# A change to a kernel

A Trainium2 kernel in raw Bass. Each change is traced through the code before it is run; then its result is given, and at the end why.

## The inputs

From the reference program:

~~~python
D_MODEL = 1024
BATCH = 1
SEQ = 512
DEPTH = 2
CHUNK = 64
N_A_LAYERS = DEPTH // 2
N_B_LAYERS = DEPTH - N_A_LAYERS
A_HEADS = 8
A_KEY_DIM = 128
A_VAL_DIM = D_MODEL // A_HEADS
A_FORGET_DIM = A_HEADS * A_KEY_DIM
A_IN_DIM = 2 * A_FORGET_DIM + 2 * D_MODEL
B_HEADS = 16
B_HEAD_DIM = D_MODEL // B_HEADS
B_DIM = B_HEADS * B_HEAD_DIM
B_PAST_CHUNKS = 8
B_BAND = (B_PAST_CHUNKS + 1) * CHUNK
REL_CLIP = 256
N_REL = REL_CLIP + CHUNK
FFN_DIM = -(-8 * D_MODEL // (3 * 256)) * 256
NORM_EPS = 1e-6
N_MOD = 6
MASK_VALUE = -1e30
MIN_FORGET = 1e-30
DEPTH_2 = 1
D_INNER = D_MODEL
M_WIDTH = D_INNER // 2
M_HEADS = 4
M_HEAD_DIM = M_WIDTH // M_HEADS
H_WIDTH = D_INNER - M_WIDTH
H_GROUPS = 8
HYENA_ORDER = 2
N_DIR = 2
CHUNK_2 = 128
FILTER_EMB = 33
FILTER_HIDDEN = 64
N_SIN = 3
DECAY_TARGET = 1e-2
FAST_DECAY_PCT = 0.3
SLOW_DECAY_PCT = 1.5
D_FF = 4 * D_MODEL
N_GATE = 2 * N_DIR * M_HEADS
EPS = 1e-6
OFF_MQ = 0
OFF_MK = OFF_MQ + M_WIDTH
OFF_HV = OFF_MK + M_WIDTH
def setup_inputs(seed=0):
    out = dict(first_inputs(seed))
    for name, value in second_inputs(seed + 1).items():
        if name != "x":
            out[name + "_2"] = value
    return out
def setup_inputs(seed=0):
    import zlib
    import numpy as np
    out = dict(_drawn_inputs(seed))
    spreads = {}
    factors = {'norm_mix': 6.774,
     'norm_ffn': 4.657,
     'a_out_norm': 7.838,
     'kv_norm': 8.0,
     'b_rel_bias': 2.927}
    for name, (base, spread) in spreads.items():
        noise = np.random.default_rng([zlib.crc32(name.encode()), seed]).standard_normal(out[name].shape)
        drawn = base * np.exp(spread * noise) if base else spread * noise
        out[name] = __import__('jax').numpy.asarray(drawn.astype(out[name].dtype))
    for name, factor in factors.items():
        out[name] = (out[name] * factor).astype(out[name].dtype)
    return out
~~~

## The kernel

This version passes the check below. Parts that the changes do not touch are left out, as marked.

~~~python
import math
from contextlib import ExitStack
import concourse.bass as bass
from concourse import mybir
F32 = mybir.dt.float32
F32R = mybir.dt.float32r
I8 = mybir.dt.int8
ALU = mybir.AluOpType
ACT = mybir.ActivationFunctionType
AX = mybir.AxisListType
P = 128
SEQ = 512
D = 1024
KC = D // P
TB = SEQ // P
SLOT = 2048
A_HEADS = 8
B_HEADS = 16
HD = D // B_HEADS
REL_CLIP = 256
CHUNK = 64
FFN = 2816
M_HEADS = 4
HW = 512
D_FF = 4 * D
FH = 64
FE = 33
NLEV = 7
EPS = 1e-6
MIN_FORGET = 1e-30
MASK_VALUE = -1e30
TWO_PI = 2 * math.pi
TWO_PI_HI = 6.28125
ROUND = 1.5 * 2.0**23
VEC_ORDER = [("c", 8), ("mod_b0", 48), ("kv_mod_b", 16), ("mod_b1", 48), ("norm_mix0", 8), ("norm_mix1", 8),
             ("norm_ffn0", 8), ("norm_ffn1", 8), ("kv_norm", 8), ("final_norm", 8), ("pre2", 8), ("post2", 8),
             ("mlp_pre2", 8), ("mlp_post2", 8), ("a_lb", 8), ("a_out_norm", 1), ("conv_w", 60), ("conv_b", 20),
             ("mlstm_norm", 4), ("hyena_norm", 4), ("filt_b", 3), ("filt_fr", 3), ("b_gates", 1)]
VEC = {}
_at = 0
for _n, _w in VEC_ORDER:
    VEC[_n] = (_at, _at + _w)
    _at += _w
NVEC = _at
FFN_CH = FFN // P
MLP_CH = D_FF // P
FFN_G = FFN_CH // 2
MLP_G = MLP_CH // 2
M_DIRECT = 8
M_HOOKED = 12
M_POOLED = M_DIRECT + M_HOOKED
M_STEPPED = [1, 3, 5, 7, *range(M_DIRECT, M_POOLED)]
def plan_stream():
    s = []
    def w(label, n, mods=0):
        for i in range(n):
            s.append(("W", label, i))
            s.extend([("M",)] * mods)
    def one(label, i, mods=0):
        s.append(("W", label, i))
        s.extend([("M",)] * mods)
    s.extend([("M",)] * M_DIRECT)
    for i in range(4):
        one("spec", i)
    for idx, (label, i) in enumerate(A_SLOTS):
        one(label, i, 1 if 1 <= idx <= M_HOOKED else 0)
    w("wo0", 4)
    left = [32]
    def ffn(layer):
        def put(label, i):
            m = min(left[0], 2 if label == "fi" and i == 1 else 1) if layer == "0" else 0
            left[0] -= m
            one(label + layer, i, m)
        for g in range(FFN_G + 1):
            if g < FFN_G:
                put("fi", 2 * g)
                put("fi", 2 * g + 1)
            if g:
                put("fo", g - 1)
    ffn("0")
    w("kk", 4, 1)
    for x in ("vv", "qq", "wo1"):
        w(x, 4)
    ffn("1")
    w("mgate", 1)
    w("mqk", 4)
    w("mv", 2)
    w("mo", 2)
    w("h2", 6)
    w("dft", 8)
    w("wo2", 4)
    for g in range(MLP_G + 1):
        if g < MLP_G:
            one("mi", g)
        if g:
            one("mout", g - 1)
    return s
A_SLOTS = [("p0", 0), ("p0", 1), ("v0", 0), ("v0", 1), ("p0", 2), ("g0", 0), ("p0", 3), ("p0", 4), ("v0", 2), ("v0", 3),
           ("p0", 5), ("p0", 6), ("g0", 1), ("p0", 7), ("g0", 2), ("g0", 3)]
HOOKS = 8
PAIR_STEPS = 10
HEAD_START = [16, 35, 46, 58, 70, 90, 101, 114, 125]
def plan_heads():
    at = {}
    for h in range(A_HEADS):
        first, gap = HEAD_START[h], HEAD_START[h + 1] - HEAD_START[h]
        for i in range(PAIR_STEPS + 1):
            at.setdefault(first + i * gap // (PAIR_STEPS + 1), []).append(("pair", h, i) if i < PAIR_STEPS else ("out", h, 0))
        out = first + PAIR_STEPS * gap // (PAIR_STEPS + 1)
        for later, kind in ((2, "columns"), (3, "diagonal"), (4, "spread"), (6, "result")):
            at.setdefault(out + later, []).append((kind, h, 0))
    return at
A_EVENTS = plan_heads()
A_PLACES = HOOKS * len(A_SLOTS)
A_LATE = [e for x in sorted(A_EVENTS) if x >= A_PLACES for e in A_EVENTS[x]]
def events_at(idx, hook):
    return A_EVENTS.get(idx * HOOKS + hook, [])
STREAM = plan_stream()
W_AT, W_LIST, M_BEFORE = {}, [], []
for _s in STREAM:
    if _s[0] == "W":
        W_AT[_s[1:]] = len(W_LIST)
        W_LIST.append(_s[1:])
    else:
        M_BEFORE.append(len(W_LIST))
W_STREAM = [s for s, item in enumerate(STREAM) if item[0] == "W"]
M_STREAM = [s for s, item in enumerate(STREAM) if item[0] == "M"]
NW = len(W_LIST)
NM = len(M_BEFORE)
NVMOD = NM // 4
(SH1_0, SC1_0, G1_0, SH2_0, SC2_0, G2_0, KSH, KSC, SH1_1, SC1_1, G1_1, SH2_1, SC2_1, G2_1) = range(14)
SCALES = {SC1_0: (0, "norm_mix0"), SC2_0: (1, "norm_ffn0"), KSC: (2, "kv_norm"), SC1_1: (3, "norm_mix1"), SC2_1: (4, "norm_ffn1")}
MODS_MIX0, MODS_FFN0, MODS_OUT0, MODS_KV, MODS_ALL = range(5)
MOD_POINTS = [(M_DIRECT, 2), (M_POOLED, 5), (24, 6), (52, 13), (NM, NVMOD)]
assert sum(b <= W_AT[("fo0", 0)] - 1 for b in M_BEFORE) == 24
assert sum(b <= W_AT[("kk", 0)] for b in M_BEFORE) == 52
def plan_outputs():
    first, ready, frees, used = {}, [], [], {}
    count = {"act": 0, "dve": 0}
    events = [0]
    def out(label, n, who, share=1, slots=()):
        first.setdefault(label, len(ready))
        for i in range(n):
            if i % share == 0:
                count[who] += 1
            frees.append((who, count[who]))
            events[0] += 1
            ready.append(events[0])
            if slots and (i + 1) % (n // len(slots)) == 0:
                used[W_AT[slots[(i + 1) // (n // len(slots)) - 1]]] = events[0]
    def part(slot):
        events[0] += 1
        used[W_AT[slot]] = events[0]
    out("filt", 3, "dve")
    for o in (0, 1):
        out(f"taps{o}", 2 * TB, "dve")
        out(f"spec{o}", 4, "act", slots=[("spec", 2 * o)])
        out(f"spec{o}", 5, "act", slots=[("spec", 2 * o + 1)])
    for label, i in A_SLOTS:
        if label == "p0":
            out(f"zf{i}", 1, "act")
            out(f"q{i}", 1, "act", slots=[(label, i)])
        elif label == "g0":
            out(f"g{i}", 2, "act", slots=[(label, i)])
        elif i % 2 == 0:
            part((label, i))
        else:
            out(f"v{i // 2}", 4, "act", slots=[(label, i)])
    out("wo0", 8, "dve", slots=[("wo0", i) for i in range(4)])
    def ffn(layer):
        for g in range(FFN_G + 1):
            if g < FFN_G:
                for i in (2 * g, 2 * g + 1):
                    out(f"fi{layer}_{i}", 2, "dve", 2, [(f"fi{layer}", i)])
            if g:
                out(f"fo{layer}_{g - 1}", 8, "dve", 1, [(f"fo{layer}", g - 1)])
    ffn("0")
    out("kk", 8, "act", slots=[("kk", i) for i in range(4)])
    for i in (0, 1):
        part(("vv", 2 * i))
        out(f"vv{i}", 4, "act", slots=[("vv", 2 * i + 1)])
    out("qq", 8, "act", slots=[("qq", i) for i in range(4)])
    out("wo1", 8, "dve", slots=[("wo1", i) for i in range(4)])
    ffn("1")
    out("mgate", 1, "act", slots=[("mgate", 0)])
# ... lines 186 to 203 left out
FIRST, READY, FREES, USED = plan_outputs()
GRAM_PER_HEAD = 11
def gram_free(j):
    h, i = divmod(j, GRAM_PER_HEAD)
    return ("dve", NLEV * h + i + 1) if i < NLEV else ("act", (GRAM_PER_HEAD - NLEV) * h + i - NLEV + 1)
NORM = {"mix0": 0, "ffn0": 9, "kv": 10, "ffn1": 11, "final": 12, "pre2": 13, "post2": 14, "mlp_pre2": 15, "mlp_post2": 16}
MAIN = {"mix0": 0, "ffn0": 1, "kv": 2, "ffn1": 3, "final": 4, "pre2": 5, "post2": 6, "mlp_pre2": 7, "mlp_post2": 8}
U_SPEC, U_MIX0, U_YA, U_FFN0, U_KV, U_MIX1, U_O, U_FFN1, U_PRE2 = 0, 8, 16, 24, 32, 40, 48, 56, 64
U_Y = [72, 80]
U_MIX2, U_MLP = 88, 96
G_SPEC, G_FFN0, G_FFN1 = 0, 8, 8 + FFN_CH
G_Z = [8 + 2 * FFN_CH, 12 + 2 * FFN_CH]
G_MLP = 16 + 2 * FFN_CH
NG = 4
MRING = 6
FROM_NORM = {"mix0": 0, "ffn0": 8, "kv": 16, "mix1": 24, "ffn1": 32, "pre2": 40, "mlp_pre2": 48}
def build(nc, A, stop=None):
    hi_ring, raw_ring = 2, 3
    ctx = ExitStack()
    with ctx:
        def sb(name, shape, dt=F32):
            return ctx.enter_context(nc.sbuf_tensor(name, shape, dt))
        def sem(name):
            return ctx.enter_context(nc.semaphore(name))
        bank = [ctx.enter_context(nc.psum_tensor(f"bank{i}", [P, SEQ], F32)) for i in range(8)]
# ... lines 229 to 235 left out
        H = sb("H", [P, KC, SEQ])
# ... lines 237 to 256 left out
        class Arena:
            def __init__(self, at=0):
                self.at = at
            def __call__(self, words):
                a = self.at
                self.at += words
                assert self.at <= pool_words, self.at
                return pool[:, a:a + words]
        def view(ap, *dims):
            letters = "abcd"[:len(dims)]
            return ap.rearrange(f"p ({' '.join(letters)}) -> p {' '.join(letters)}", **dict(zip(letters, dims)))
# ... lines 268 to 338 left out
        spec_dram = nc.dram_tensor("spectra", (2, 2, TB, P, HW), F32).ap()
# ... lines 340 to 354 left out
        n_col, n_root, n_diag, n_bc = (sem(x) for x in ("n_col", "n_root", "n_diag", "n_bc"))
        u_t, u_h, u_l = sem("u_t"), sem("u_h"), sem("u_l")
        g_h, g_l = sem("g_h"), sem("g_l")
        vlink, plink = sem("vlink"), sem("plink")
# ... lines 359 to 378 left out
        def vcol(name, i=0):
            return vec[:, VEC[name][0] + i:VEC[name][0] + i + 1]
        def vcols(name):
            return vec[:, VEC[name][0]:VEC[name][1]]
        def mcol(v, c):
            return modc[:, v * KC + c:v * KC + c + 1]
        def summed(m):
            return (m_hooked, M_STEPPED.index(m) + 1) if m < M_POOLED else (m_pooled, m - M_POOLED + 1)
        def free_of(n):
            who, value = FREES[n]
            return free[who], value
        def used(label, i):
            return USED[W_AT[(label, i)]]
        def released(n):
            names = {v: k for k, v in NORM.items()}
            if n not in names:
                return a_yd, n
            name = names[n]
            if name in ("final", "post2"):
                return h_upd, 8 if name == "final" else 16
            return u_t, FROM_NORM["mix1" if name == "kv" else name] + 8
        def finished(name, c):
            first = {"ffn0": "wo0", "kv": f"fo0_{FFN_G - 1}", "ffn1": "wo1", "final": f"fo1_{FFN_G - 1}", "post2": "wo2",
                     "mlp_post2": f"mout{MLP_G - 1}"}
            if name == "mix0":
                return x_in, 16
            if name in ("pre2", "mlp_pre2"):
                return h_upd, (0 if name == "pre2" else 8) + c + 1
            return free_of(FIRST[first[name]] + c)
        def left_half(ap, m):
            return ap.rearrange("p (n two m) -> p n two m", two=2, m=m)[:, :, 0, :]
        def right_half(ap, m):
            return ap.rearrange("p (n two m) -> p n two m", two=2, m=m)[:, :, 1, :]
        @block.sync
        def _(sp):
            sp.dma_start(vec[:, :], A["vec"]).then_inc(vec_in, 16)
            sp.dma_start(f_w1[0:FE, :], A["filt_w1"]).then_inc(filt_in, 16)
            sp.dma_start(f_z[0:FE, :], A["filt_z"]).then_inc(filt_in, 16)
            sp.dma_start(f_w2[0:FH, :, :], A["filt_w23"]).then_inc(filt_in, 16)
            where = []
            w = m = 0
            for s, item in enumerate(STREAM):
                if s >= raw_ring:
                    kind, n = where[s - raw_ring]
                    if kind == "W":
                        sp.wait_ge(lo_done, n + 1)
                    elif n < M_DIRECT and n not in M_STEPPED:
                        sp.wait_ge(mod_sum, n + 1)
                    else:
                        sp.wait_ge(*summed(n))
                if item[0] == "W":
                    src = A["wts"][W_SOURCE[w]]
                    where.append(("W", w))
                    w += 1
                else:
                    src = A["wts"][M_SOURCE + m]
                    where.append(("M", m))
                    m += 1
                sp.dma_start(raw[s % raw_ring][:, :], src).then_inc(raw_in[s % raw_ring], 16)
            sp.wait_ge(h_upd, 24)
            sp.dma_start(A["out"].rearrange("(c p) t -> p c t", p=P), H[:, :, :]).then_inc(out_done, 16)
            sp.wait_ge(out_done, 16)
        @block.gpsimd
        def _(pl):
            links = [0]
            def link(ins):
                ins.then_inc(plink, 1)
                links[0] += 1
                pl.wait_ge(plink, links[0])
            def sum_mods():
                pl.wait_ge(u_l, U_FFN0 + KC)
                for m in range(M_POOLED, NM):
                    s = M_STREAM[m]
                    src = raw[s % raw_ring]
                    pl.wait_ge(raw_in[s % raw_ring], 16 * (s // raw_ring + 1))
                    chunks = src[:, :].rearrange("p (k c) -> p k c", k=KC)
                    link(pl.tensor_tensor(chunks, chunks, cact[:, :].unsqueeze(2).broadcast_to((P, KC, 256)), ALU.mult))
                    link(pl.tensor_tensor(src[:, 0:1024], src[:, 0:1024], src[:, 1024:2048], ALU.add))
                    link(pl.tensor_tensor(src[:, 0:512], src[:, 0:512], src[:, 512:1024], ALU.add))
                    if m >= MRING:
                        pl.wait_ge(mod_sum, m - MRING + 1)
                    pl.tensor_tensor(macc[:, m % MRING, :], src[:, 0:256], src[:, 256:512], ALU.add).then_inc(m_pooled, 1)
            pl.memset(zcol[:, 0:1], 0.0).then_inc(const_ready, 1)
            pl.memset(zcol[:, 1:2], EPS).then_inc(const_ready, 1)
            pl.memset(onec[:, :], 1.0).then_inc(const_ready, 1)
            pl.memset(ones[:, :], 1.0).then_inc(const_ready, 1)
            pl.dma_start(f_w4[0:FH, :], A["filt_w4"]).then_inc(taps_in, 16)
            pl.dma_start(win, A["window"]).then_inc(taps_in, 16)
            pl.dma_start(f_bias[0:1, :], A["filt_bias"]).then_inc(taps_in, 16)
            pl.dma_start(ident[:, :], A["ident"]).then_inc(taps_in, 16)
            pl.dma_start(masks, A["masks"]).then_inc(mask_in, 16)
            pl.wait_ge(mask_in, 16)
            pl.tensor_copy(a_mask, masks.rearrange("p (l t) -> p l t", l=NLEV)).then_inc(mask_ready, 1)
            sum_mods()
            pl.wait_ge(*finished("kv", KC - 1))
            for h in range(B_HEADS + 1):
                if h < B_HEADS:
                    if h >= 2:
                        pl.wait_ge(at_sc, 4 * (h - 1))
                    pl.dma_start(b_T[:, h % 2, :], A["rel"][h]).then_inc(rel_in[h % 2], 16)
                if h:
                    g = h - 1
                    pl.wait_ge(rel_in[g % 2], 16 * (g // 2 + 1))
                    pl.memset(b_T[0:CHUNK, g % 2, SEQ - CHUNK:SEQ], MASK_VALUE).then_inc(rel_ready, 1)
            pl.wait_ge(*finished("final", KC - 1))
            pl.dma_start(m_tri, A["tri"]).then_inc(m_in, 16)
            pl.dma_start(m_sel[0:M_HEADS, :, :], A["sel"]).then_inc(m_in, 16)
            pl.wait_ge(m_in, 32)
            def mask_of(h):
                for d in range(2):
                    pl.wait_ge(ml_w, 2 * h + d + 1)
                    for i in range(TB):
                        c = m_off[d][i] + (0 if d == 0 else i * P)
                        w = m_w[:, 2 * (h % 2) + d, c:c + P]
                        last = pl.tensor_tensor(w, w, m_tri[:, d, :], ALU.mult)
                    last.then_inc(ml_m, 1)
            mask_of(0)
            for h in range(M_HEADS):
                pl.wait_ge(ml_p, 8 * (h + 1))
                if h:
                    pl.wait_ge(ml_den, h)
                for d in range(2):
                    blocks = [m_w[:, 2 * (h % 2) + d, m_off[d][i]:] for i in range(TB)]
# ... lines 502 to 523 left out
        def _(pe):
            events = [0]
            def three(out, lh, ll, rh, rl, start, stop):
                pe.matmul(out, lh, rh, start=start, stop=False, skip_group_check=True)
                pe.matmul(out, lh, rl, start=False, stop=False, skip_group_check=True)
                return pe.matmul(out, ll, rh, start=False, stop=stop, skip_group_check=True)
            def complete(mm, n=None, slot=None):
                mm.then_inc(product, 1)
                events[0] += 1
                assert n is None or READY[n] == events[0], (n, READY[n], events[0])
                assert slot is None or USED[slot] == events[0], (slot, USED[slot], events[0])
            def claim(n):
                if n >= 4:
                    pe.wait_ge(*free_of(n - 4))
                return bank[n % 4]
            def weights(label, i):
                w = W_AT[(label, i)]
                pe.wait_ge(lo_done, w + 1)
                return w, w_hi[w % hi_ring], w_lo[w % hi_ring]
            def mods(w):
                for m in range(M_DIRECT, NM):
                    if M_BEFORE[m] == w:
                        for sums, vectors in MOD_POINTS:
                            if sums == m:
                                pe.wait_ge(mod_col, vectors)
                        mod_columns(m)
            def mod_columns(m):
                pe.wait_ge(*summed(m))
                for j in range(2):
                    mm = pe.matmul(bank[7][:, 2 * m + j:2 * m + j + 1],
                                   macc[:, m % MRING, j * P:(j + 1) * P], onec[:, :], start=True, stop=True)
                mm.then_inc(mod_sum, 1)
            def direct_mod(m):
                s = M_STREAM[m]
                src = raw[s % raw_ring]
                pe.wait_ge(cact_ready, 1)
                pe.wait_ge(raw_in[s % raw_ring], 16 * (s // raw_ring + 1))
                for j in range(2):
                    for k in range(KC):
                        c = k * 256 + j * P
                        mm = pe.matmul(bank[7][:, 2 * m + j:2 * m + j + 1], src[:, c:c + P], cact[:, k:k + 1],
                                       start=(k == 0), stop=(k == KC - 1))
                mm.then_inc(mod_sum, 1)
            def wait_u(count):
                pe.wait_ge(u_l, count)
            def slot_std(label, i, first, count, nout=2, hook=None):
                w, hi, lo = weights(label, i)
# ... lines 571 to 582 left out
            def slot_tok(label, i, first, count, hook=None):
                w, hi, lo = weights(label, i)
                for kk in range(4):
                    k = 4 * (i % 2) + kk
                    wait_u(count + k + 1)
                    for j in range(4):
# ... lines 589 to 592 left out
                        if k == KC - 1:
                            complete(mm, first + j, w if j == 3 else None)
                        elif kk == 3 and j == 3:
                            complete(mm, slot=w)
                        if hook and j % 2:
                            hook(2 * kk + j // 2)
                mods(w)
            def slot_four(label, i, first, hi_src, lo_src, ready, start=True, stop=True):
# ... lines 601 to 604 left out
                for k in range(4):
                    pe.wait_ge(*ready(k))
                    for j in range(4):
                        c = k * 512 + j * P
                        mm = three(bank[(first + j) % 4][:, :], hi[:, c:c + P], lo[:, c:c + P], hi_src[:, k, :], lo_src[:, k, :],
                                   start and k == 0, stop and k == 3)
                        if k == 3 and stop:
                            complete(mm, first + j, w if j == 3 and i >= 0 else None)
                        elif k == 3 and j == 3:
                            complete(mm, slot=w)
                mods(w)
            def slot_out(label, g, first, gcount):
                w, hi, lo = weights(label, g)
                for j in range(8):
                    b = claim(first + j)
                    for k in range(2):
                        pe.wait_ge(g_l, gcount + 2 * g + k + 1)
                        c = k * D + j * P
                        r = (2 * g + k + gcount) % NG
                        mm = three(b[:, :], hi[:, c:c + P], lo[:, c:c + P], g_hi[:, r, :], g_lo[:, r, :], k == 0, k == 1)
                    complete(mm, first + j, w if j == 7 else None)
                mods(w)
            def norm_cols(n, src):
                for j in range(TB):
                    mm = pe.matmul(bank[6][:, j:j + 1], src[:, j * P:(j + 1) * P], onec[:, :], start=True, stop=True)
                mm.then_inc(n_col, 1)
            def norm_bc(n):
                pe.wait_ge(n_diag, n + 1)
                pe.matmul(bank[6][:, :], ones[:, :], diag[:, :, :], start=True, stop=True).then_inc(n_bc, 1)
            def norm(name):
                n = NORM[name]
                pe.wait_ge(sq_add, 8 * (MAIN[name] + 1))
                if n:
                    pe.wait_ge(*released(n - 1))
                norm_cols(n, ssum)
                norm_bc(n)
# ... lines 641 to 655 left out
            for o in (0, 1):
                for t in range(TB):
                    for d in (0, 1):
# ... lines 659 to 661 left out
                        complete(pe.matmul(b[:, :], f_h[0:FH, 2, t * P:(t + 1) * P], f_w4[0:FH, c:c + HW], start=True, stop=True), n)
                    if o == 0 and t == 0:
                        mod_columns(5)
                    if o == 0 and t == 1:
                        direct_mod(6)
                    if o == 0 and t == 2:
                        mod_columns(7)
                first = FIRST[f"spec{o}"]
                sums = (g_hi, g_lo) if o == 0 else (u_hi[:, 4:8, :], u_lo[:, 4:8, :])
                difs = (u_hi[:, 0:4, :], u_lo[:, 0:4, :]) if o == 0 else (g_hi, g_lo)
                slot_four("spec", 2 * o, first, *sums,
                          (lambda k: (g_l, k + 1)) if o == 0 else (lambda k: (u_l, 4 + k + 1)))
                if o == 0:
                    pe.wait_ge(sq_add, 8)
                    norm_cols(0, ssum)
                w, hi, lo = weights("spec", 2 * o + 1)
                for j in range(5):
                    b = claim(first + 4 + j)
                    sh, sl = difs if j else sums
                    for k in range(4):
                        pe.wait_ge(*((u_l, k + 1) if o == 0 else (g_l, 4 + k + 1)))
                        c = k * 512 + max(j - 1, 0) * P
                        mm = three(b[:, :], hi[:, c:c + P], lo[:, c:c + P], sh[:, k, :], sl[:, k, :], k == 0, k == 3)
# ... lines 685 to 688 left out
            def gram_bank(j):
                if j >= 2:
                    who, value = gram_free(j - 2)
                    pe.wait_ge(gfree[who], value)
                return bank[4 + j % 2]
# ... lines 694 to 736 left out
            def head_cols(h):
                pe.wait_ge(gfree["act"], 4 * (h + 1))
                pe.wait_ge(*released(h))
                norm_cols(1 + h, sq[h % 2])
            def do(events):
                for kind, h, step in events:
                    if kind == "pair":
                        pairs(h, step)
                    elif kind == "out":
                        head_out(h)
                    elif kind == "columns":
                        head_cols(h)
                    elif kind == "spread":
                        norm_bc(1 + h)
            for idx, (label, i) in enumerate(A_SLOTS):
                def hook(k, idx=idx):
                    do(events_at(idx, k))
# ... lines 754 to 760 left out
            for i in range(4):
                slot_std("wo0", i, FIRST["wo0"] + 2 * i, U_YA)
            def ffn(layer, ucount, gcount):
                for g in range(FFN_G + 1):
                    if g < FFN_G:
                        for i in (2 * g, 2 * g + 1):
                            slot_std(f"fi{layer}", i, FIRST[f"fi{layer}_{i}"], ucount)
                    if g:
                        slot_out(f"fo{layer}", g - 1, FIRST[f"fo{layer}_{g - 1}"], gcount)
            norm("ffn0")
            ffn("0", U_FFN0, G_FFN0)
            norm("kv")
            for i in range(4):
                slot_std("kk", i, FIRST["kk"] + 2 * i, U_KV)
            for i in range(4):
                slot_tok("vv", i, FIRST[f"vv{i // 2}"], U_KV)
            for i in range(4):
                slot_std("qq", i, FIRST["qq"] + 2 * i, U_MIX1)
            pe.wait_ge(free["act"], FREES[FIRST["qq"] + 7][1])
            def scores(h):
                for j in range(TB):
                    if h:
                        pe.wait_ge(at_sc, 4 * (h - 1) + j + 1)
                    n = (j + 1) * P
                    r = (h % 2) * HD
                    pe.matmul(bank[j][:, 0:n], b_q[r:r + HD, h // 2, j * P:n], b_k[r:r + HD, h // 2, 0:n],
                              start=True, stop=True).then_inc(at_s, 1)
            def turn(h):
                pe.wait_ge(at_p, h + 1)
                for j in range(TB):
                    n = 4 * h + j
                    if n >= 2:
                        pe.wait_ge(at_pt, n - 1)
                    for i in range(j + 1):
                        c = b_off[j] + i * P
                        mm = pe.matmul(bank[4 + j % 2][:, i * P:(i + 1) * P], b_s[h % 2][:, c:c + P], b_dg[:, h % 2, j, :],
                                       start=True, stop=True)
                    mm.then_inc(at_tr, 1)
            def weighted(h):
                pe.wait_ge(at_pt, 4 * (h + 1))
                r = (h % 2) * HD
                if h % 2 == 0 and h >= 4:
                    pe.wait_ge(u_l, U_O + h // 2 - 1)
                for i in range(TB):
                    mm = pe.matmul(bank[6 + h // 2 % 2][r:r + HD, i * P:SEQ], b_v[:, i, h * HD:(h + 1) * HD], b_pt[:, i, i * P:SEQ],
                                   start=(i == 0), stop=(i == 3), skip_group_check=True)
                mm.then_inc(at_o, 1)
# ... lines 808 to 843 left out
            def bounds(h):
                for d in range(2):
                    if h:
                        pe.wait_ge(ml_a, 2 * h)
                    pe.matmul(bank[d][:, :], m_sel[0:M_HEADS, h, :], gi[0:M_HEADS, d, :],
                              start=True, stop=True).then_inc(ml_mb, 1)
# ... lines 850 to 910 left out
            for o in (0, 1):
# ... lines 912 to 921 left out
                slot_four("dft", 4 * o + 2, FIRST[f"iy{o}"], u_hi[:, 0:4, :], u_lo[:, 0:4, :],
                          lambda k, o=o: (u_l, U_Y[o] + 2 * k + 1), stop=False)
                slot_four("dft", 4 * o + 3, FIRST[f"iy{o}"], u_hi[:, 4:8, :], u_lo[:, 4:8, :],
                          lambda k, o=o: (u_l, U_Y[o] + 2 * k + 2), start=False)
            pe.wait_ge(hy_n, 4)
            for c in range(4):
# ... lines 928 to 943 left out
        def _(act):
            fed = [0]
            def feed(upto):
                while fed[0] <= min(upto, NW - 1):
                    w = fed[0]
                    s = W_STREAM[w]
                    act.wait_ge(raw_in[s % raw_ring], 16 * (s // raw_ring + 1))
                    if w >= hi_ring:
                        act.wait_ge(product, USED[w - hi_ring])
                    act.activation(w_hi[w % hi_ring][:, :], raw[s % raw_ring][:, :], ACT.Copy).then_inc(hi_done, 1)
                    fed[0] += 1
            def ahead(label, i):
                feed(W_AT[(label, i)] + hi_ring - 1)
            def read(n):
                act.wait_ge(product, READY[n])
                return bank[n % 4]
            def evacuate(n, dst, func=ACT.Copy, **kw):
                act.activation(dst, read(n)[:, :], func, **kw).then_inc(free["act"], 1)
            def squares(name, src, chunks=range(KC)):
                for c in chunks:
                    act.wait_ge(*finished(name, c))
                    if 8 * MAIN[name] + c >= 2:
                        act.wait_ge(sq_add, 8 * MAIN[name] + c - 1)
                    act.activation(sq[c % 2], src[:, c, :], ACT.Square).then_inc(sq_done, 1)
            def root(n):
                act.wait_ge(n_col, n + 1)
                scale = 1.0 / P if 1 <= n <= A_HEADS else 1.0 / D
                act.activation(rt[:, 0:TB], bank[6][:, 0:TB], ACT.Sqrt, bias=zcol[:, 1:2], scale=scale).then_inc(n_root, 1)
            def upper_u(name, count, shift, reuse, between=None):
                fp = FROM_NORM[name]
                for c in range(KC):
                    act.wait_ge(u_t, fp + c + 1)
                    act.wait_ge(product, reuse(c))
                    act.activation(u_hi[:, c, :], tn[c % 4], ACT.Identity, bias=shift(c)).then_inc(u_h, 1)
                    if between and c % 2:
                        between(c // 2)
            def modulated(name, count, scale, shift, reuse, between=None):
                act.wait_ge(mod_col, shift + 1)
                upper_u(name, count, lambda c: mcol(shift, c), reuse, between)
            def plain(name, count, gain, reuse):
                upper_u(name, count, lambda c: zcol[:, 0:1], reuse)
# ... lines 985 to 1092 left out
            def split_y(heads):
                for h in heads:
                    act.wait_ge(a_gated, h + 1)
                    act.wait_ge(product, used("g0", 3))
                    act.activation(u_hi[:, h, :], a_y[:, h, :], ACT.Copy).then_inc(u_h, 1)
            split_y(range(A_HEADS))
            for i in range(4):
                ahead("wo0", i)
                squares("ffn0", H, (2 * i, 2 * i + 1))
            def ffn(layer, ucount, gcount, sg):
                ahead_done = 0
                for g in range(FFN_G + 1):
                    if g < FFN_G:
                        for i in (2 * g, 2 * g + 1):
                            n = FIRST[f"fi{layer}_{i}"]
                            ahead(f"fi{layer}", i)
                            if i >= 2:
                                act.wait_ge(*free_of(FIRST[f"fi{layer}_{i - 2}"] + 1))
                            act.activation(ff_s[:, i % 2, :], read(n)[:, :], ACT.Silu).then_inc(sg_done, 1)
                            act.wait_ge(*free_of(n + 1))
                            if g >= 2:
                                act.wait_ge(product, used(f"fo{layer}", g - 2))
                            act.activation(g_hi[:, (gcount + i) % NG, :], ff_h[:, i % 2, :], ACT.Copy).then_inc(g_h, 1)
                    if g:
                        ahead(f"fo{layer}", g - 1)
            root(NORM["ffn0"])
            modulated("ffn0", U_FFN0, SC2_0, SH2_0, lambda c: used("wo0", 3))
            ffn("0", U_FFN0, G_FFN0, 0)
            squares("kv", H)
            root(NORM["kv"])
            modulated("kv", U_KV, KSC, KSH, lambda c: used("fi0", FFN_CH - 1))
            for i in range(4):
                ahead("kk", i)
# ... lines 1126 to 1137 left out
            def exponential(h, j):
                x = 4 * (h % 2) + j
                act.wait_ge(at_mx, 4 * h + j + 1)
                s = b_s[h % 2][:, b_off[j]:b_off[j] + (j + 1) * P]
                act.activation(s, s, ACT.Exp, bias=b_mx[:, x:x + 1], accum_out=b_sm[:, x:x + 1]).then_inc(at_e, 1)
# ... lines 1143 to 1170 left out
            def middle_tap(n, c, count):
                act.activation(cv[:, count % 2, :], read(n)[:, :], ACT.Identity, bias=vcol("conv_b", c),
                               scale=vcol("conv_w", 20 + c)).then_inc(cv_y, 1)
            def query_key(c):
                act.wait_ge(*free_of(FIRST["mqk"] + c))
                act.activation(m_qk[:, c, :], cv[:, c % 2, :], ACT.Silu).then_inc(cv_q, 1)
# ... lines 1177 to 1202 left out
            def weights_of(h):
                for d in range(2):
                    act.wait_ge(ml_a, 2 * h + d + 1)
                    w = m_w[:, 2 * (h % 2) + d, :]
                    act.activation(w, w, ACT.Exp, scale=-1.0).then_inc(ml_w, 1)
# ... lines 1208 to 1223 left out
            def turned(c):
                act.wait_ge(tr_done, c + 1)
                b = bank[4 + c % 2][:, :].rearrange("p (j f) -> p j f", j=TB)
                act.activation(h_tok[c // 4][:, :, (c % 4) * P:(c % 4 + 1) * P], b, ACT.Copy).then_inc(tr_ev, 1)
# ... lines 1228 to 1273 left out
            for c in range(4):
                act.wait_ge(hy_tr, c + 1)
                act.wait_ge(u_l, U_MIX2 + 4 + max(c - 1, 0))
                act.activation(uf[c % 2], bank[4 + c % 2][:, :], ACT.Identity, bias=zcol[:, 0:1],
                               scale=vcol("hyena_norm", c)).then_inc(hy_yf, 1)
# ... lines 1279 to 1308 left out
        def _(dve):
            links = [0]
            def link(ins):
                ins.then_inc(vlink, 1)
                links[0] += 1
                dve.wait_ge(vlink, links[0])
            fed = [0]
            def take_mods(point):
                sums, vectors = MOD_POINTS[point]
                dve.wait_ge(mod_sum, sums)
                for e in range(MOD_POINTS[point - 1][1] if point else 0, vectors):
                    b0 = VEC["mod_b0"][0] + e * KC
                    dve.tensor_tensor(modc[:, e * KC:(e + 1) * KC], bank[7][:, e * KC:(e + 1) * KC], vec[:, b0:b0 + KC],
# ... lines 1322 to 1328 left out
            def feed(upto):
                while fed[0] <= min(upto, NW - 1):
                    w = fed[0]
                    dve.wait_ge(hi_done, w + 1)
                    dve.tensor_tensor(w_lo[w % hi_ring][:, :], raw[W_STREAM[w] % raw_ring][:, :], w_hi[w % hi_ring][:, :].bitcast(F32),
                                      ALU.subtract).then_inc(lo_done, 1)
                    fed[0] += 1
            def ahead(label, i):
                feed(W_AT[(label, i)] + hi_ring - 1)
            def read(n):
                dve.wait_ge(product, READY[n])
                return bank[n % 4]
            def lower_u(n, k, src):
                dve.wait_ge(u_h, n + 1)
                dve.tensor_tensor(u_lo[:, k, :], src, u_hi[:, k, :].bitcast(F32), ALU.subtract).then_inc(u_l, 1)
            def lower_g(n, src):
                dve.wait_ge(g_h, n + 1)
                dve.tensor_tensor(g_lo[:, n % NG, :], src, g_hi[:, n % NG, :].bitcast(F32), ALU.subtract).then_inc(g_l, 1)
            def add_square(name, c):
                k = MAIN[name]
                dve.wait_ge(sq_done, 8 * k + c + 1)
                if c == 0:
                    if NORM[name]:
                        dve.wait_ge(n_col, NORM[name])
                    dve.tensor_copy(ssum, sq[0]).then_inc(sq_add, 1)
                else:
                    dve.wait_ge(sq_add, 8 * k + c)
                    dve.tensor_tensor(ssum, ssum, sq[c % 2], ALU.add).then_inc(sq_add, 1)
            def sums(name):
                for c in range(KC):
                    add_square(name, c)
            def on_diagonal(dst, col):
                return dve.tensor_tensor(dst, ident[:, :].unsqueeze(1).broadcast_to((P, TB, P)),
                                         col.unsqueeze(2).broadcast_to((P, TB, P)), ALU.mult)
            def factors(n):
                dve.wait_ge(n_root, n + 1)
                link(dve.reciprocal(rc[:, 0:TB], rt[:, 0:TB]))
                if n:
                    dve.wait_ge(n_bc, n)
                on_diagonal(diag, rc[:, 0:TB]).then_inc(n_diag, 1)
            def normalised(name, n, count, gain, shift=None):
# ... lines 1370 to 1372 left out
                def lower(c):
                    dve.wait_ge(u_h, count + c + 1)
                    hi = u_hi[:, c, :].bitcast(F32)
                    if shift is None:
                        ins = dve.tensor_tensor(u_lo[:, c, :], tn[c % 4], hi, ALU.subtract)
                    else:
                        ins = dve.scalar_tensor_tensor(u_lo[:, c, :], tn[c % 4], mcol(shift, c), hi, ALU.add, ALU.subtract)
                    ins.then_inc(u_l, 1)
                for c in range(KC):
                    if c >= 4:
                        dve.wait_ge(u_l, count + c - 3)
                    dve.scalar_tensor_tensor(tn[c % 4], H[:, c, :], gain(c), bank[6][:, :], ALU.mult, ALU.mult).then_inc(u_t, 1)
                    if c >= 2:
# ... lines 1386 to 1388 left out
            def modulated(name, n, count, scale, shift):
                idx = SCALES[scale][0]
                dve.wait_ge(acol_done, idx + 1)
                normalised(name, n, count, lambda c: acol[:, idx * KC + c:idx * KC + c + 1], shift)
            def residual(first, c, gate, before):
                n = FIRST[first] + c
                b = read(n)
                dve.wait_ge(*before)
                dve.scalar_tensor_tensor(H[:, c, :], b[:, :], mcol(gate, c), H[:, c, :], ALU.mult, ALU.add).then_inc(free["dve"], 1)
# ... lines 1398 to 1419 left out
            for i in range(3):
# ... lines 1421 to 1427 left out
                link(dve.scalar_tensor_tensor(r, k, -(TWO_PI - TWO_PI_HI), r, ALU.mult, ALU.add))
                dve.tensor_scalar(s, r, 3.1415925, -3.1415925, ALU.min, ALU.max).then_inc(f_red, 1)
                for x in range(KC):
                    sum_mod(2 * i + 1, x)
# ... lines 1432 to 1434 left out
            def lower_taps(o, t):
                for x in (0, 1):
                    src = tap[:, 2 * x + t % 2, :]
                    if o == x:
                        lower_g(4 * o + t, src)
                    else:
                        lower_u(4 * o + t, 4 * o + t, src)
            for o in (0, 1):
                for t in range(TB):
# ... lines 1444 to 1453 left out
                    if t:
                        lower_taps(o, t - 1)
                    if o == 0 and t == 2:
                        feed(0)
                lower_taps(o, TB - 1)
# ... lines 1459 to 1471 left out
            def head_keys(h):
                lb, oml, noml = (lbt[:, x, h:h + 1] for x in (4, 5, 6))
                f, k = a_tot[:, h % 2, :], a_k[:, h % 2, :]
                dve.wait_ge(*free_of(FIRST[f"zf{h}"]))
                link(dve.tensor_scalar(f, zf, oml, lb, ALU.mult, ALU.add))
                dve.tensor_scalar(f, f, MIN_FORGET, None, ALU.max)
                if h >= 2:
                    dve.wait_ge(gram_ready, GRAM_PER_HEAD * (h - 2) + 10)
                dve.tensor_scalar(k, zf, 1.0, noml, ALU.subtract, ALU.mult).then_inc(a_keys, 1)
# ... lines 1481 to 1506 left out
            def do(events):
                for kind, h, step in events:
                    if kind == "pair" and step <= NLEV + 1:
                        level(h, step)
                    elif kind == "diagonal":
                        factors(1 + h)
                    elif kind == "result":
                        dve.wait_ge(a_os, h + 1)
                        dve.wait_ge(n_bc, 1 + h + 1)
                        dve.scalar_tensor_tensor(a_y[:, h, :], bank[6][:, :], vcol("a_out_norm"), uf[h % 2], ALU.mult, ALU.mult).then_inc(a_yd, 1)
            def gated(h):
                dve.wait_ge(a_yd, h + 1)
                dve.wait_ge(*free_of(FIRST[f"g{h // 2}"] + h % 2))
                dve.tensor_tensor(a_y[:, h, :], a_y[:, h, :], a_gate[:, h % 4, :], ALU.mult).then_inc(a_gated, 1)
            results = gates = gated_heads = 0
            for idx, (label, i) in enumerate(A_SLOTS):
                for k in range(HOOKS):
                    do(events_at(idx, k))
                    results += sum(kind == "result" for kind, _, _ in events_at(idx, k))
                    if gated_heads < min(results, gates):
                        gated(gated_heads)
                        gated_heads += 1
# ... lines 1529 to 1542 left out
            for i in range(4):
                ahead("wo0", i)
                for c in (2 * i, 2 * i + 1):
                    residual("wo0", c, G1_0, (x_in, 16))
                    if c:
                        add_square("ffn0", c - 1)
            def ffn(layer, gcount, sg, gate, mixer, after):
                def lag(i):
                    if i >= 0:
                        lower_g(gcount + i, ff_h[:, i % 2, :])
                for g in range(FFN_G + 1):
                    if g < FFN_G:
                        for i in (2 * g, 2 * g + 1):
                            n = FIRST[f"fi{layer}_{i}"]
                            ahead(f"fi{layer}", i)
                            lag(i - 1)
                            dve.wait_ge(sg_done, sg + i + 1)
                            dve.tensor_tensor(ff_h[:, i % 2, :], ff_s[:, i % 2, :], read(n + 1)[:, :], ALU.mult).then_inc(free["dve"], 1)
                    else:
                        lag(FFN_CH - 1)
                    if g:
                        if g == 1 and layer == "0":
                            take_mods(MODS_OUT0)
                        for c in range(KC):
                            before = FIRST[mixer] if g == 1 else FIRST[f"fo{layer}_{g - 2}"]
                            residual(f"fo{layer}_{g - 1}", c, gate, free_of(before + c))
                            if c == 1:
                                ahead(f"fo{layer}", g - 1)
                            if g == FFN_G and c:
                                add_square(after, c - 1)
            add_square("ffn0", KC - 1)
# ... lines 1574 to 1577 left out
            factors(NORM["kv"])
            take_mods(MODS_KV)
            modulated("kv", NORM["kv"], U_KV, KSC, KSH)
            for label in ("kk", "vv"):
                for i in range(4):
# ... lines 1583 to 1588 left out
                def maximum(j):
                    x = 4 * (h % 2) + j
                    dve.wait_ge(at_sc, 4 * h + j + 1)
                    dve.tensor_reduce(b_mx[:, x:x + 1], b_s[h % 2][:, b_off[j]:b_off[j] + (j + 1) * P], AX.X, ALU.max,
                                      negate=True).then_inc(at_mx, 1)
# ... lines 1594 to 1607 left out
            def inverse_sums(h):
                x = 4 * (h % 2)
                dve.wait_ge(at_e, 4 * (h + 1))
                link(dve.reciprocal(b_rc[:, x:x + 4], b_sm[:, x:x + 4]))
                on_diagonal(b_dg[:, h % 2, :, :], b_rc[:, x:x + 4]).then_inc(at_p, 1)
            inverse_sums(0)
            for h in range(B_HEADS):
                if h + 1 < B_HEADS:
                    inverse_sums(h + 1)
                if h + 2 < B_HEADS:
                    scores(h + 2)
                if h and h % 2 == 0:
                    lower_u(U_O + h // 2 - 1, h // 2 - 1, bank[6 + (h // 2 - 1) % 2][:, :])
            lower_u(U_O + 7, 7, bank[7][:, :])
# ... lines 1622 to 1642 left out
            def outer_taps(n, c, count):
                y, b = cv[:, count % 2, :], read(n)
                w = VEC["conv_w"][0]
                dve.wait_ge(cv_y, count + 1)
                link(dve.scalar_tensor_tensor(y[:, 1:SEQ], b[:, 0:SEQ - 1], vec[:, w + c:w + c + 1], y[:, 1:SEQ], ALU.mult, ALU.add))
                dve.scalar_tensor_tensor(y[:, 0:SEQ - 1], b[:, 1:SEQ], vec[:, w + 40 + c:w + 40 + c + 1], y[:, 0:SEQ - 1],
                                         ALU.mult, ALU.add).then_inc(free["dve"], 1)
# ... lines 1650 to 1657 left out
            def order(ap, d):
                return ap[:, d, :] if d == 0 else ap[:, d, ::-1]
            for i in range(4):
# ... lines 1661 to 1663 left out
                if i == 0:
                    dve.wait_ge(mg_l, 1)
                    link(dve.scalar_tensor_tensor(r_f, r_f, 0.0, r_t, ALU.min, ALU.subtract))
                    for d in range(2):
                        ins = dve.tensor_tensor_scan(order(r_t, d), order(r_f, d), order(r_f, d), 0.0, ALU.add, ALU.bypass)
# ... lines 1669 to 1683 left out
            def exponents(h):
                if h >= 2:
                    dve.wait_ge(ml_den, h - 1)
                for d in range(2):
                    dve.wait_ge(ml_mb, 2 * h + d + 1)
                    for i in range(TB):
                        a, z = (i * P, SEQ) if d == 0 else (0, (i + 1) * P)
                        o = m_off[d][i]
                        x = (d * TB + i) * M_HEADS + h
                        ins = dve.tensor_scalar(m_w[:, 2 * (h % 2) + d, o:o + z - a], bank[d][:, a:z], m_cc[:, x:x + 1], 0.0,
                                                ALU.subtract, ALU.max)
                    ins.then_inc(ml_a, 1)
# ... lines 1696 to 1732 left out
            for o in (0, 1):
# ... lines 1734 to 1736 left out
                def lower_product(f, o=o):
                    lower_u(U_Y[o] + 2 * f, f, h_t[:, 2 + 2 * (f % 2), :])
                    lower_u(U_Y[o] + 2 * f + 1, 4 + f, h_t[:, 3 + 2 * (f % 2), :])
                for f in range(4):
# ... lines 1741 to 1743 left out
                    if f >= 2:
                        dve.wait_ge(u_l, U_Y[o] + 2 * (f - 1))
                    dve.wait_ge(sp_in[f % 2], 32 * (e // 2 + 1))
                    dve.wait_ge(*free_of(FIRST[f"fa{o}_{f}"]))
# ... lines 1748 to 1792 left out
            def add_normalised(name, gain, before, after=None):
                dve.wait_ge(n_bc, NORM[name] + 1)
                for c in range(KC):
                    link(dve.scalar_tensor_tensor(tn[c % 2], Facc[:, c, :], vcol(gain, c), bank[6][:, :], ALU.mult, ALU.mult))
                    dve.tensor_tensor(H[:, c, :], H[:, c, :], tn[c % 2], ALU.add).then_inc(h_upd, 1)
                    if after and c:
                        add_square(after, c - 1)
                dve.wait_ge(h_upd, before + KC)
# ... lines 1801 to 1806 left out
            def lower_hidden(i):
                lower_g(G_MLP + i, ff_h[:, i % 2, :])
            for g in range(MLP_G + 1):
# ... lines 1810 to 1820 left out
                if g:
                    for c in range(KC):
                        if c == 2:
                            ahead("mout", g - 1)
                        if c in (4, 5) and g < MLP_G:
                            lower_hidden(2 * g + c - 4)
                        b = read(FIRST[f"mout{g - 1}"] + c)
                        if g == 1:
                            dve.tensor_copy(Facc[:, c, :], b[:, :]).then_inc(free["dve"], 1)
                        else:
                            dve.wait_ge(*free_of(FIRST[f"mout{g - 2}"] + c))
                            dve.tensor_tensor(Facc[:, c, :], Facc[:, c, :], b[:, :], ALU.add).then_inc(free["dve"], 1)
                        if g == MLP_G and c:
                            add_square("mlp_post2", c - 1)
            add_square("mlp_post2", KC - 1)
            factors(NORM["mlp_post2"])
            add_normalised("mlp_post2", "mlp_post2", 16)
def table_of(label, i):
    if label == "spec":
        return "cos" if i % 2 == 0 else "sin"
    if label == "dft":
        return ("cos", "sin", "cos", "sin_back")[i % 4]
    return None
W_SOURCE, PACKED = [], []
# ... lines 1845 to 1849 left out
M_SOURCE = len(PACKED)
def pack(inputs):
# ... lines 1852 to 1854 left out
    def columns(v):
        return np.asarray(v).reshape(-1, P).T
    table = np.zeros((P, NVEC), np.float32)
    def put(name, value):
        a, z = VEC[name]
        assert value.shape[1] == z - a, name
        table[:value.shape[0], a:z] = value
    put("c", columns(f["c"]))
# ... lines 1863 to 1889 left out
    def by_rows(w, k):
        return w.reshape(k, P, -1).transpose(1, 0, 2)
    w_in, w2 = f["a_w_in"][0], f["w_in_2"]
    kv = f["kv_w"]
    def std(w, i):
        return by_rows(w[:, 256 * i:256 * (i + 1)], KC)
    def pair(w, a, b):
        return by_rows(np.concatenate([w[:, a:a + P], w[:, b:b + P]], 1), KC)
    def tok(w, i):
        n, half = divmod(i, 2)
        return by_rows(w[half * 512:(half + 1) * 512, n * 512:(n + 1) * 512], 4)
    def rows(w, g):
        return by_rows(w[256 * g:256 * (g + 1)], 2)
    def slot(label, i):
# ... lines 1904 to 1907 left out
        if label == "g0":
            return std(w_in[:, 3072:], i)
        if label[:2] in ("fi", "fo"):
            n = int(label[2])
            return pair(f["ffn_w_in"][n], P * i, FFN + P * i) if label[1] == "i" else rows(f["ffn_w_out"][n], i)
# ... lines 1913 to 1960 left out
def kernel(**inputs):
# ... lines 1962 to 1966 left out
    for name, a in pack(inputs).items():
        a = np.ascontiguousarray(a)
        arrays[f"in_{name}"] = a
        A[name] = nc.dram_tensor(f"in_{name}", a.shape, mybir.dt.from_np(a.dtype), kind="ExternalInput").ap()
    A["out"] = nc.dram_tensor("out", (D, SEQ), F32, kind="ExternalOutput").ap()
# ... lines 1972 to 1975 left out
~~~

## The check

Each version is built for the chip and then run in the instruction-level simulator with its race detector on. The run must end, and the outputs must be finite and agree with the reference within bounds. A version can fail by a data race, a semaphore race, a deadlock, NaN or inf, wrong values, a read of memory that it has not written, or a refusal by the build. The simulator fills memory that was never written with NaN and refuses most reads of bytes that still belong to an earlier tile.

## Change 1, to the kernel above

~~~diff
--- before.py
+++ after.py
@@ -68,7 +68,7 @@
     left = [32]
     def ffn(layer):
         def put(label, i):
-            m = min(left[0], 2 if label == "fi" and i == 1 else 1) if layer == "0" else 0
+            m = min(left[0], {("fi", 0): 0, ("fi", 2): 2}.get((label, i), 1)) if layer == "0" else 0
             left[0] -= m
             one(label + layer, i, m)
         for g in range(FFN_G + 1):
@@ -132,7 +132,7 @@
 SCALES = {SC1_0: (0, "norm_mix0"), SC2_0: (1, "norm_ffn0"), KSC: (2, "kv_norm"), SC1_1: (3, "norm_mix1"), SC2_1: (4, "norm_ffn1")}
 MODS_MIX0, MODS_FFN0, MODS_OUT0, MODS_KV, MODS_ALL = range(5)
 MOD_POINTS = [(M_DIRECT, 2), (M_POOLED, 5), (24, 6), (52, 13), (NM, NVMOD)]
-assert sum(b <= W_AT[("fo0", 0)] - 1 for b in M_BEFORE) == 24
+assert sum(b <= W_AT[("fo0", 0)] for b in M_BEFORE) == 24
 assert sum(b <= W_AT[("kk", 0)] for b in M_BEFORE) == 52
 def plan_outputs():
     first, ready, frees, used = {}, [], [], {}
@@ -448,6 +448,8 @@
             def sum_mods():
                 pl.wait_ge(u_l, U_FFN0 + KC)
                 for m in range(M_POOLED, NM):
+                    if m == MOD_POINTS[MODS_KV][0]:
+                        pl.wait_ge(u_l, U_KV + KC)
                     s = M_STREAM[m]
                     src = raw[s % raw_ring]
                     pl.wait_ge(raw_in[s % raw_ring], 16 * (s // raw_ring + 1))
~~~

### Trace

1. The hunks.
 - `put` in `plan_stream`: M items after `fi0` slots 0, 1, 2 become 0, 1, 2 instead of 1, 2, 1. This touches `STREAM`, `M_BEFORE`, `M_STREAM` and the `raw` ring order.
 - The assertion on `M_BEFORE` goes from `W_AT[("fo0", 0)] - 1` to `W_AT[("fo0", 0)]`.
 - `sum_mods` on gpsimd gains `pl.wait_ge(u_l, U_KV + KC)`, value 40, at m = 52.

2. The plan by hand. M0 to M19 come earlier: 8 direct and 12 hooked. Let F = `W_AT[("fi0", 0)]`; slot order is fi 0, 1 (F, F+1), fi 2, 3 (F+2, F+3), fo 0 (F+4), fi 4 (F+5).
 - Before: M20 has `M_BEFORE` F+1, M21 and M22 F+2, M23 F+3, M24 F+4.
 - After: M20 has F+2, M21 and M22 F+3, M23 F+4, M24 F+5.
 - `("fo", 0)` is not in the dict, so it gets 1.

3. Do all 32 still fit? Three are placed through slot index 2, then one each, so the 32nd falls at index 31 of the 33 slots 0..32. `left[0]` is then 0. The `kk` slots add 4, so NM = 56 and NVMOD = 14, matching `range(14)`.

4. Do the assertions hold? `b <= F+4` counts M0 to M23, which is 24. For `kk`, M51 lies at or before `W_AT[("kk", 0)]` and M52 one after it, so 52 holds. The build is not stopped here.

5. Where does PE now do M23? `mods(w)` takes m when `M_BEFORE[m] == w`, and it is the last line of `slot_out`. M23 is therefore done with w = F+4, at the end of `slot_out("fo0", 0, ...)`, after all eight j. Formerly it was done at the end of the fi 3 slot, before any `fo0` output. `mod_columns(23)` carries `mm.then_inc(mod_sum, 1)`, the 24th increment.

6. Who waits for the 24th? In the vector `ffn`, at g = 1 of layer "0", `take_mods(MODS_OUT0)` stands before the loop of `residual`. Its printed line is `dve.wait_ge(mod_sum, sums)` with `MOD_POINTS[2]` = (24, 6). It is partly left out, but this wait is printed. Each sum raises `mod_sum` once, so with only M0 to M22 done the value is 23 and VectorE stays there.

7. Can PE reach the end of `slot_out` without VectorE? Inside it each j runs `claim(first + j)`, which is `pe.wait_ge(*free_of(n - 4))`.
 - For j = 0..3, n - 4 lies in the last fi outputs (fi 2 and fi 3, two each). They are freed by the `ff_h` multiplies, which VectorE issues before `take_mods`.
 - For j = 4, n - 4 is `fo0_0` output 0. The plan gives `out(f"fo{layer}_{g - 1}", 8, "dve", 1, ...)`, so its free count is reached by `residual("fo0_0", 0, ...)`.
 - That `residual` follows `take_mods` in VectorE's program. The Trainium skill has the VectorE queue strict FIFO, so it cannot run ahead of the wait.

8. Is there an escape? The only printed increments of `mod_sum` are in `mod_columns` and `direct_mod`, both on PE. PE's stream is held at the wait for j = 4, so the M23 matmuls behind it are not issued. The skill allows only LDWEIGHTS to be pulled ahead; matmuls keep program order. The cycle is PE j = 4 → free["dve"] → VectorE `residual` 0 → `mod_sum` 24 → PE `mods(F+4)`. It depends on no timing. M23 being summed early on gpsimd (`m_pooled`) changes nothing, since the column matmul is what counts.

9. Do the other readers of the moved items hold?
 - Load waits and `W_STREAM`/`M_STREAM` are all derived from `STREAM`, so ring indices agree across queues.
 - `mods` has `pe.wait_ge(mod_col, vectors)` for m = 24, now at fi 4, after `fo0` in PE order; that is behind the same stall.
 - For `macc`, gpsimd waits `mod_sum >= m - MRING + 1`; M23 needs 18, met by M17.

10. Is the gpsimd wait itself a cycle? `u_l` 40 needs the `kv` modulation, which needs `mod_sum` 52, meaning M0 to M51. None of those lies behind the wait at m = 52. PE takes M52 at the end of `kk` slot 1, whose operands are the same `u_l` values. It closes.

11. The re-planned stream satisfies its own loosened assertion, and the added `u_l` wait is sound. The decisive fault is that the 24th modulation sum now follows the eight outputs of `fo0` slot 0, four of which need banks that VectorE frees only after that sum. Every schedule meets it, before any output is written, so the forecast is that the run stalls in the first FFN.

Verdict before the run: it deadlocks (chance of passing: 3 in 100).

### Result

The version deadlocked.

~~~text
DeadlockException: Deadlock detected!
simulate(): machine quiescent with 10 timeline(s) still parked — deadlock:
  Core 0: PE waits for DVE, DVE waits for PE.
  Core 0: PE is stuck at I-3542 (EventSemaphore, just before kernel.py:529): out_free_dve (Sem113) is 31 and must be >= 32. DVE I-16572 (TensorScalarPtr, kernel.py:1399) would add 1, but comes 2 instructions after I-16568, where DVE is stuck; 427 more instructions would add to it.
  Core 0: DVE is stuck at I-16568 (TensorTensor, kernel.py:1323): mod_sum (Sem108) is 23 and must be >= 24. PE I-3579 (Matmult, kernel.py:555) would add 1, but comes 29 instructions after I-3542, where PE is stuck; 32 more instructions would add to it.
  Core 0: ACT is stuck at I-13556 (Activation, kernel.py:955): product (Sem111) is 91 and must be >= 95. PE I-3549 (Matmult, kernel.py:531) would add 1, but comes 6 instructions after I-3542, where PE is stuck; 509 more instructions would add to it.
  Core 0: SP is stuck at I-168 (DMACopy, kernel.py:437): lo_done (Sem104) is 29 and must be >= 30. DVE I-16577 (TensorTensor, kernel.py:1335) would add 1, but comes 5 instructions after I-16568, where DVE is stuck; 135 more instructions would add to it.
~~~

## Trying a fix

Step 7 found this, with 8 closing the cycle: PE I-3542 needs out_free_dve 32, has 31; DVE I-16568 needs mod_sum 24, has 23. ACT and SP only follow. M23 must precede fo0's outputs; calling mods first in slot_out keeps the new plan and its assertion.

~~~diff
--- before.py
+++ after.py
@@ -618,4 +618,5 @@
             def slot_out(label, g, first, gcount):
                 w, hi, lo = weights(label, g)
+                mods(w)
                 for j in range(8):
                     b = claim(first + j)
@@ -626,5 +627,4 @@
                         mm = three(b[:, :], hi[:, c:c + P], lo[:, c:c + P], g_hi[:, r, :], g_lo[:, r, :], k == 0, k == 1)
                     complete(mm, first + j, w if j == 7 else None)
-                mods(w)
             def norm_cols(n, src):
                 for j in range(TB):
~~~

M23 is loaded before the fo0 weights and its macc slot needs only mod_sum 18, so PE reaches the 24th increment before the first claim. M24 stays at fi 4 behind mod_col 6, and M51 merely moves to the head of the last fo0 slot. Product counts do not change. The risk is an earlier PE wait on m_pooled in every fo0 slot, or a second fault at M52; both chains appear to close. Chance of passing: 90 in 100.

The patched version passed the check.

The pass bears out the cycle and shows that the kept plan and the gpsimd wait run; it says nothing of a chip, where this was not run. The patch cures the fault. It also moves the sums of the ten other `fo0` slots ahead of their outputs, which the fault did not require. "M23 must precede fo0's outputs" is too strong: a place between the claims for j = 3 and j = 4 would also break the cycle.

## Why change 1 failed

The rule comes from the code and the message: in-order streams deadlock when each waits on an increment that its partner issues later. The original assertion, with its `- 1`, counted only sums due before `fo0` slot 0 and would have refused this plan. A chip would hang too, since its engines have separate instruction streams joined only by semaphores and no increment is reachable (not run).

The trace in hindsight. Steps 5 to 8 decided it, and they hold: M23 at the end of `slot_out`, the wait for 24 before `residual`, and the claim at j = 4. Recounted: 3 sums through slot index 2, the 32nd at index 31 of 33, NM = 20 + 32 + 4 = 56, and M23's ring wait 23 - 6 + 1 = 18. Step 6 rested on `take_mods`, whose wait is printed; the former place of M23 in step 5 rests on the left-out tail of `slot_std`. Step 10's added gpsimd wait stays in the patched version, so it does not block the simulated run.

To carry over. When a stream plan moves a sum to a later weight slot, check whether the engine that waits for the sum frees, only after that wait, a bank or other resource that the issuing stream must claim before it issues the sum. Treat an ordering assertion that a change loosens as the possible guard for exactly that.
